# A change to a kernel

A Trainium2 kernel in raw Bass. Each change is traced through the code before it is run; then its result is given, and at the end why.

## The inputs

From the reference program:

~~~python
D_MODEL = 1024
BATCH = 1
SEQ = 1024
DEPTH = 1
CTX_LEN = 256
GRID_W = 64
D_MIX = D_MODEL
W_A = D_MIX // 4
W_B = D_MIX // 4
W_C = D_MIX // 4
W_D = D_MIX - W_A - W_B - W_C
MLSTM_HEADS = 4
MLSTM_HD = W_A // MLSTM_HEADS
MLSTM_CHUNK = 64
SGU_GROUPS = 4
SGU_GD = W_B // SGU_GROUPS
SGU_CHUNK = 128
CONV_WIDTH = 31
CONV_PAD = CONV_WIDTH // 2
S5_P = 16
S5_GROUPS = W_D // S5_P
S5_N = 64
D_FF = -(-8 * D_MODEL // (3 * 256)) * 256
ALPHA = (2 * DEPTH) ** 0.25
BETA = (8 * DEPTH) ** -0.25
LN_EPS = 1e-5
OFF_B = 4 * W_A + 4 * MLSTM_HEADS
OFF_C = OFF_B + 2 * W_B
OFF_D = OFF_C + 2 * W_C
P_IN = OFF_D + W_D
_first_inputs = first_inputs
_narrow_inputs = first_inputs
EPS = 1e-6
CONV_WIDTH_2 = 4
MIX_WIDTH = 2 * D_MODEL
ATT_HEAD_DIM = 64
ATT_WIDTH = MIX_WIDTH // 4
ATT_HEADS = ATT_WIDTH // ATT_HEAD_DIM
Q_BLOCK = 128
SSD_HEAD_DIM = 64
SSD_WIDTH = MIX_WIDTH // 2
SSD_HEADS = SSD_WIDTH // SSD_HEAD_DIM
SSD_GROUPS = 2
SSD_STATE = 128
SSD_CHUNK = 128
DT_MIN = 0.001
def setup_inputs(seed=0):
    out = dict(first_inputs(seed))
    for name, value in second_inputs(seed + 1).items():
        if name != "x":
            out[name + "_2"] = value
    return out
def setup_inputs(seed=0):
    import zlib
    import numpy as np
    out = dict(_drawn_inputs(seed))
    spreads = {}
    factors = {'s5_glu_b': 8.0,
     'norm_g_2': 6.458,
     'q_norm_g_2': 8.0,
     'k_norm_g_2': 8.0,
     'forget_b_2': 8.0,
     'ssd_conv_b_2': 64.0,
     'ssd_dt_bias_2': 2.919,
     'ssd_d_2': 200.0,
     'ssd_norm_g_2': 47.361,
     'lru_conv_b_2': 8.0,
     'lru_w_a_2': 6.585,
     'lru_b_a_2': 200.0,
     'lru_w_x_2': 3.319,
     'lru_b_x_2': 64.0}
    for name, (base, spread) in spreads.items():
        noise = np.random.default_rng([zlib.crc32(name.encode()), seed]).standard_normal(out[name].shape)
        drawn = base * np.exp(spread * noise) if base else spread * noise
        out[name] = jnp.asarray(drawn.astype(out[name].dtype))
    for name, factor in factors.items():
        out[name] = (out[name] * factor).astype(out[name].dtype)
    return out
~~~

## The kernel

This version passes the check below. Parts that the changes do not touch are left out, as marked.

~~~python
import math
from contextlib import ExitStack, contextmanager
import concourse.bass as bass
from concourse import mybir
P = 128
F32 = mybir.dt.float32
ALU = mybir.AluOpType
ACT = mybir.ActivationFunctionType
AX = mybir.AxisListType.X
PSB = 512
D = 1024
KT = D // P
# ... lines 13 to 37 left out
SSD_W, SSD_H, SSD_P, SSD_G, SSD_N, SSD_C = 1024, 16, 64, 2, 128, 128
# ... lines 39 to 374 left out
def stage_mlstm(nc, I, S):
# ... lines 376 to 403 left out
    with memory(S) as ctx:
        s = semaphores(nc, S, ctx, "ml", "kt ktc vs st stc rows dd m0 m1 scores w ahead states intra inter scaled sum dve"
# ... lines 406 to 409 left out
        with block_of(nc, S) as block:
            @block.tensor
            def _(pe):
# ... lines 413 to 468 left out
                mm.then_inc(s.st, 1)
                pe.wait_ge(s.ktc, 4)
                for i in range(NT):
# ... lines 472 to 480 left out
                    mm.then_inc(s.st, 1)
# ... lines 482 to 498 left out
            def _(pool):
                for n, i in enumerate(order):
                    if n >= 2:
                        pool.wait_ge(s.st, n - 1)
# ... lines 503 to 515 left out
            def _(act):
                def state(i):
                    act.wait_ge(s.st, i + 2)
                    nc.scalar.activation(PS[:, i, :, :, :].rearrange("p a d v -> p (a d v)"),
                                         pE[:, (i + 1) % 2, 0:4 * V1], ACT.Copy).then_inc(s.stc, 1)
                act.wait_ge(s.st, 1)
# ... lines 522 to 658 left out
def s5_views(S):
    A = S.arena
    V = Views()
    DT = 2 * KT
    NS = S5CC + S5C
# ... lines 664 to 681 left out
    V.st = [A.view(SV0 + i * DT * NS, DT, NS) for i in range(2)]
# ... lines 683 to 689 left out
def stage_front(nc, I, S):
    V = s5_views(S)
    A = S.arena
    DT, NS = 2 * KT, S5CC + S5C
# ... lines 694 to 746 left out
    st, mv, var = A.view(z, NT, 6), A.view(z + 48, NT, 2), A.view(z + 64, NT)
# ... lines 748 to 764 left out
    with memory(S) as ctx:
        s = semaphores(nc, S, ctx, "fr", "w0 w1 w2 w3 wt wd wk ws rows done free kept u ut h_d h_a wv0")
# ... lines 767 to 780 left out
        with block_of(nc, S) as block:
            @block.sync
            def _(sp):
# ... lines 784 to 796 left out
                sp.dma_start(S.kept[0], A.view(X0, TILE8)).then_inc(s.kept, 16)
# ... lines 798 to 1095 left out
            def _(dve):
# ... lines 1097 to 1125 left out
                def input_output_weights():
# ... lines 1127 to 1146 left out
                    dve.wait_ge(s.kept, 16)
# ... lines 1148 to 1263 left out
                def gating_norm():
# ... lines 1265 to 1267 left out
                    for i in range(NT):
                        o = nc.vector.bn_stats(st[:, i, :], S.sv[:, i, :])
                    step(o)
                    for i in range(NT):
                        o = nc.vector.bn_aggr(mv[:, i, :], st[:, i, :])
# ... lines 1273 to 1385 left out
def stage_s5(nc, I, S):
    V = s5_views(S)
    A = S.arena
    DT = 2 * KT
    NS = S5CC + S5C
# ... lines 1391 to 1398 left out
    st = A.view(SV0, 2, DT, NS)
# ... lines 1400 to 1411 left out
    with memory(S) as ctx:
# ... lines 1413 to 1418 left out
        with block_of(nc, S) as block:
# ... lines 1420 to 1443 left out
            def _(pe):
# ... lines 1445 to 1483 left out
                def outputs(half):
                    for i in range(4):
# ... lines 1486 to 1489 left out
                        for d in range(2):
# ... lines 1491 to 1493 left out
                            for ri in range(2):
                                for e in range(2):
                                    part = slice(64 * e, 64 * e + 64)
                                    mm = pe.matmul(o[e], st[part, ri, t, c0:c0 + S5C], ca[ri][part, t, first:first + P],
# ... lines 1498 to 1556 left out
            def _(dve):
                done = 0
                for n in range(0, DT, 2):
# ... lines 1560 to 1582 left out
                    for i in range(2):
                        dve.wait_ge(s.dve, done + 2 + i + 1)
                        nc.vector.tensor_tensor(w[i], g[i], tim[i], ALU.mult)
                        nc.vector.tensor_tensor(st[:, :, n + i, :], g[i], tre[i], ALU.mult).then_inc(s.dve, 1)
                    for i in range(2):
                        dve.wait_ge(s.dve, done + 4 + i + 1)
                        nc.vector.tensor_tensor(st[:, 0, n + i, :], st[:, 0, n + i, :], w[i][:, 1, :], ALU.add)
                        c = nc.vector.tensor_tensor(st[:, 1, n + i, :], st[:, 1, n + i, :], w[i][:, 0, :], ALU.subtract)
# ... lines 1591 to 1662 left out
def stage_back(nc, I, S):
# ... lines 1664 to 1700 left out
    kept_in = S.kept[0].rearrange("p (k t) -> p k t", t=T)
    kept = S.kept[1].rearrange("p (k t) -> p k t", t=T)
# ... lines 1703 to 1737 left out
    with ExitStack() as ctx:
# ... lines 1739 to 1760 left out
        with nc.Block() as block:
# ... lines 1762 to 1876 left out
            def _(pool):
# ... lines 1878 to 1933 left out
                for half in range(2):
# ... lines 1935 to 1937 left out
                    for g in range(2):
                        pool.wait_ge(s.final, KT * half + 4 * g + 4)
                        pool.dma_start(kept[:, 4 * g:4 * g + 4, cut[half]],
# ... lines 1941 to 2642 left out
def ssd_small(S):
    A = S.arena
    V = Views()
    V.dtok, V.dt, V.adt, V.et, V.e, V.ln, V.ww = (A.view(SM0 + 128 * i, NT, SSD_H) for i in range(7))
# ... lines 2647 to 2649 left out
class SsdProjection:
# ... lines 2651 to 2787 left out
    def scalar(self, act):
# ... lines 2789 to 2803 left out
        for x, q in enumerate(self.quarters):
# ... lines 2805 to 2822 left out
            if x == 2:
                act.wait_ge(s.sums, 1)
                for n, dst in enumerate((V.ea, V.ds, V.et)):
# ... lines 2826 to 3525 left out
                            a = query_columns(g, j)
                            for e in range(2):
                                dve.wait_ge(s.soft, 2 * k + e + 1)
                                b = pw[:, (2 * k + e) % 3, a:a + P]
                                nc.vector.tensor_tensor(b, b, early, ALU.add).then_inc(s.early, 1)
                        if j == 0 and n:
                            sums(n - 1)
                        if j == 0 and n >= 2:
                            reciprocals(n - 2)
                        if n == H - 1 and j == 4:
                            for a in range(2):
                                dve.wait_ge(s.fhi, a + 1)
                                nc.vector.tensor_tensor(W.part[:, 0, 1, a * T:(a + 1) * T], W.raw[0][:, a * T:(a + 1) * T],
                                                        W.part[:, 0, 0, a * T:(a + 1) * T].bitcast(F32), ALU.subtract)\
                                    .then_inc(s.flo, 1)
                reciprocals(H - 2)
                n, (p, g) = H - 1, halves[H - 1]
                dve.wait_ge(s.num, 2 * H)
                nc.vector.tensor_tensor(num[:, n % 2, :], num[:, n % 2, :], za[:, p, g * HALF:(g + 1) * HALF], ALU.mult)\
                    .then_inc(s.last, 1)
                dve.wait_ge(s.num, 2 * H + 2)
                nc.vector.reciprocal(inv[:, n % 2, :], inv[:, n % 2, :]).then_inc(s.inv, 1)
                dve.wait_ge(s.inv, 1)
                dve.wait_ge(s.last, 1)
                nc.vector.tensor_tensor(mix[:, p, g * HALF:(g + 1) * HALF], num[:, n % 2, :], inv[:, n % 2, :], ALU.mult)
def stage_ssd(nc, I, S):
    A = S.arena
    NC, HG = T // SSD_C, SSD_H // SSD_G
    zs = A.view(ZS0, NT, SSD_W)
    xt = A.view(XT0, NT, SSD_W)
    bt = A.view(BT0, NT, SSD_G * SSD_N)
    xc = A.view(XC0, 12, T)
    V = ssd_small(S)
    dt, adt, ea, ds, et, dsk = V.dt, V.adt, V.ea, V.ds, V.et, V.dsk
    at = XC0
    R = A.view(at, SSD_H, P)
    E = [A.view(at + 2048 * (1 + i), SSD_H, P) for i in range(2)]
    xds = A.view(at + 6144, SSD_W)
    st = A.view(at + 7168, SSD_W)
    yy = [A.view(YY0 + i * 1024, SSD_W) for i in range(2)]
    at = YY0 + 2048
    ident_r, early_r = S.ss_ident, S.ss_early
    diag = A.view(at + 256, 2, P)
    ms = A.view(M_SMALL + 256, NC, 2)
    eps = A.view(M_SMALL + 272, 2)
    assert at + 512 <= SM0
    bh = lambda v: v.unsqueeze(2).broadcast_to([P, SSD_H, SSD_P])
    hd = lambda v: v.rearrange("p (h d) -> p h d", d=SSD_P)
    flat = lambda v: v.rearrange("p a b -> p (a b)")
    gn, _ = COL["ssd_norm_g_2"]
    w = I["w_in_2"].rearrange("l (k p) n -> p (l k) n", p=P)
    S.lru_part = rounded(nc, S, "lj_first", XT0, 2, 2, T)
    lru_raw = [A.view(XT0 + (4 + i) * T, T) for i in range(2)]
    S.past_ssd = ExitStack()
    with memory(S) as ctx:
        v = semaphores(nc, S, ctx, "lv", "r0 r1 hi lo")
        S.ssd_sent = semaphores(nc, S, S.past_ssd, "sz", "sent")
        s = semaphores(nc, S, ctx, "ss", "consts R skip xdt xds G seg E M offs decayed added Y summed y_ok kept st_mm"
                                      " upd sq ms root inv diag turned outa outd")
        pa = S.lru_banks = psum(nc, S.past_ssd, "ss_a", 3, PSB)
        pg = psum(nc, ctx, "ss_g", PSB)
        pd = psum(nc, ctx, "ss_d", 2, PSB)
        po = psum(nc, ctx, "ss_o", 2, PSB)
        with block_of(nc, S) as block:
            @block.sync
            def _(sp):
                for c in range(NC):
                    if c in (4, 5):
                        sp.wait_ge(s.Y, c + 1)
                        sp.wait_ge(s.st_mm, c + 1)
                        sp.dma_start(lru_raw[c - 4].rearrange("p (k c) -> p k c", c=P),
                                     w[:, :, XL_OFF + (c - 4) * P:XL_OFF + (c - 3) * P]).then_inc((v.r0, v.r1)[c - 4], 16)
                    sp.wait_ge(s.outa, 4 * c + 4)
                    sp.wait_ge(s.outd, c + 1)
                    sp.dma_start(S.kept_mix[0][:, c * SSD_W:(c + 1) * SSD_W], zs[:, c, :]).then_inc(S.ssd_sent.sent, 16)
            @block.gpsimd
            def _(pool):
                for c in range(NC):
                    if c >= 2:
                        pool.wait_ge(s.sq, 2 * c - 2)
                    pool.tensor_tensor(hd(yy[c % 2]), hd(xt[:, c, :]), bh(dsk), ALU.mult).then_inc(s.skip, 1)
                    pool.wait_ge(s.skip, c + 1)
                    pool.tensor_tensor(hd(xt[:, c, :]), hd(xt[:, c, :]), bh(dt[:, c, :]), ALU.mult).then_inc(s.xdt, 1)
                    if c + 1 < NC:
                        pool.wait_ge(s.seg, 4 * c + 4)
                        pool.tensor_tensor(R, S.t_le.unsqueeze(1).broadcast_to([P, SSD_H, P]),
                                           adt[:, c + 1, :].unsqueeze(2).broadcast_to([P, SSD_H, P]), ALU.mult)\
                            .then_inc(s.R, 1)
                        pool.wait_ge(s.xdt, c + 1)
# ... lines 3615 to 3620 stand in the diff
                    tok = slice(c * P, (c + 1) * P)
                    if c:
                        pe.wait_ge(s.M, 2 * c)
                    for g in range(SSD_G):
                        mm = pe.matmul(pg[:, g * P:(g + 1) * P], xc[:, 8 + g, tok], xc[:, 10 + g, tok],
                                       start=True, stop=True)
                    mm.then_inc(s.G, 1)
                    if c:
                        pe.wait_ge(s.R, c)
                    for q in range(4):
                        u = 4 * c + q
                        if u >= 3:
                            pe.wait_ge(s.E, u - 2)
                        pe.matmul(pa[:, u % 3, :], S.t_gt, R[:, 4 * q:4 * q + 4, :].rearrange("p h l -> p (h l)"),
                                  start=True, stop=False)
                        pe.matmul(pa[:, u % 3, :].rearrange("p (h l) -> p h l", l=P), ident_r[:, :],
                                  early_r[:, :].unsqueeze(1).broadcast_to([P, 4, P]), start=False, stop=True)\
                            .then_inc(s.seg, 1)
                def turn(c):
                    pe.wait_ge(s.diag, 2 * c + 2)
                    for k in range(8):
                        t = pe.matmul(pd[:, k // 4, (k % 4) * P:(k % 4 + 1) * P], zs[:, c, k * P:(k + 1) * P],
                                      diag[:, k // 4, :], start=True, stop=True)
                    t.then_inc(s.turned, 1)
                decays(0)
                for c in range(NC):
                    tok = slice(c * P, (c + 1) * P)
                    if c:
                        pe.wait_ge(s.upd, c)
                        for g in range(SSD_G):
                            mm = pe.matmul(po[:, g, :], xc[:, 10 + g, tok], st[:, g * HALF:(g + 1) * HALF],
                                           start=True, stop=True)
                        mm.then_inc(s.offs, 1)
                    pe.wait_ge(s.xdt, c + 1)
                    if c >= 2:
                        pe.wait_ge(s.outa, 4 * c - 4)
                        pe.wait_ge(s.outd, c - 1)
                    for h in range(SSD_H):
                        if h % HG == 0:
                            pe.wait_ge(s.M, 2 * c + h // HG + 1)
                        o = pd[:, h // HG, (h % HG) * SSD_P:(h % HG + 1) * SSD_P]
                        mm = pe.matmul(o, E[c % 2][:, h, :], xt[:, c, h * SSD_P:(h + 1) * SSD_P], start=True, stop=True)
                    mm.then_inc(s.Y, 1)
                    if c == 0:
                        decays(1)
                    if c + 1 < NC:
                        pe.wait_ge(s.xds, c + 1)
                        if c:
                            pe.wait_ge(s.added, c)
                        for g in range(SSD_G):
                            mm = pe.matmul(po[:, g, :], bt[:, c, g * P:(g + 1) * P], xds[:, g * HALF:(g + 1) * HALF],
                                           start=True, stop=True)
                        mm.then_inc(s.st_mm, 1)
                    if c + 2 < NC:
                        decays(c + 2)
                    if 0 < c < NC - 1:
                        pe.wait_ge(s.y_ok, c + 1)
                        turn(c - 1)
                def lru_products(n, h, passes):
                    for a, b in passes:
                        for k in range(KT):
                            pe.matmul(pa[:, 2 * n + h, :], S.lru_part[:, n, a, k * P:(k + 1) * P],
                                      S.h2(b, k, h * HALF, HALF), start=(k == 0 and a == 0 and b == 0),
                                      stop=(k == KT - 1 and a == 1), skip_group_check=True)
                pe.wait_ge(s.E, 4 * NC)
                pe.wait_ge(v.hi, 1)
                lru_products(0, 0, THREE[:2])
                pe.wait_ge(s.y_ok, NC)
                turn(NC - 2)
                pe.wait_ge(v.lo, 1)
                lru_products(0, 0, THREE[2:])
                lru_products(0, 1, THREE[:1])
                pe.wait_ge(s.outa, 4 * NC - 4)
                pe.wait_ge(s.outd, NC - 1)
                turn(NC - 1)
                lru_products(0, 1, THREE[1:])
                pe.wait_ge(v.lo, 2)
                lru_products(1, 0, THREE)
            @block.scalar
            def _(act):
                def decays(c):
                    for q in range(4):
                        u = 4 * c + q
                        act.wait_ge(s.seg, u + 1)
                        if c >= 2:
                            act.wait_ge(s.Y, c - 1)
                        nc.scalar.activation(E[c % 2][:, 4 * q:4 * q + 4, :],
                                             pa[:, u % 3, :].rearrange("p (h l) -> p h l", l=P), ACT.Exp)\
                            .then_inc(s.E, 1)
                def out(c):
                    act.wait_ge(s.turned, c + 1)
                    for k in range(4):
                        nc.scalar.activation(zs[:, c, k * P:(k + 1) * P], pd[:, 0, k * P:(k + 1) * P], ACT.Copy,
                                             scale=S.cols[:, gn + k:gn + k + 1]).then_inc(s.outa, 1)
                def root(c):
                    act.wait_ge(s.ms, c + 1)
                    nc.scalar.activation(ms[:, c, :], ms[:, c, :], ACT.Sqrt).then_inc(s.root, 1)
                decays(0)
                decays(1)
                for c in range(NC):
                    if c + 2 < NC:
                        decays(c + 2)
                    for g in range(2):
                        act.wait_ge(s.y_ok, c + 1)
                        nc.scalar.activation(yy[c % 2][:, g * HALF:(g + 1) * HALF], zs[:, c, g * HALF:(g + 1) * HALF],
                                             ACT.Square, accum_out=ms[:, c, g:g + 1]).then_inc(s.sq, 1)
                    if 0 < c < NC - 1:
                        out(c - 1)
                    if c == NC - 2:
                        for n in range(2):
                            act.wait_ge((v.r0, v.r1)[n], 16)
                            nc.scalar.activation(S.lru_part[:, n, 0, :], lru_raw[n], ACT.Copy).then_inc(v.hi, 1)
                    root(c)
                out(NC - 2)
                out(NC - 1)
            @block.vector
            def _(dve):
                nc.vector.memset(eps, EPS).then_inc(s.consts, 1)
                def products(c):
                    dve.wait_ge(s.G, c + 1)
                    for g in range(SSD_G):
                        dve.wait_ge(s.E, 4 * c + 2 * g + 2)
                        e = E[c % 2][:, g * HG:(g + 1) * HG, :]
                        nc.vector.tensor_tensor(e, e, pg[:, g * P:(g + 1) * P].unsqueeze(1).broadcast_to([P, HG, P]),
                                                ALU.mult).then_inc(s.M, 1)
                def norm(c):
                    dve.wait_ge(s.root, c + 1)
                    nc.vector.reciprocal(ms[:, c, :], ms[:, c, :]).then_inc(s.inv, 1)
                    dve.wait_ge(s.inv, c + 1)
                    if c:
                        dve.wait_ge(s.turned, c)
                    for g in range(2):
                        nc.vector.tensor_tensor(diag[:, g, :], S.ident, ms[:, c, g:g + 1].broadcast_to([P, P]), ALU.mult)\
                            .then_inc(s.diag, 1)
                def out(c):
                    dve.wait_ge(s.turned, c + 1)
                    nc.vector.tensor_tensor(zs[:, c, HALF:].rearrange("p (k t) -> p k t", t=P),
                                            pd[:, 1, :].rearrange("p (k t) -> p k t", t=P),
                                            S.cols[:, gn + 4:gn + 8].unsqueeze(2).broadcast_to([P, 4, P]), ALU.mult)\
                        .then_inc(s.outd, 1)
                def mean(c):
                    dve.wait_ge(s.sq, 2 * c + 2)
                    if c == 0:
                        dve.wait_ge(s.consts, 1)
                    nc.vector.scalar_tensor_tensor(out=ms[:, c, :], in0=ms[:, c, :], scalar=1.0 / HALF, in1=eps,
                                                   op0=ALU.mult, op1=ALU.add).then_inc(s.ms, 1)
                products(0)
                for c in range(NC):
                    y = yy[c % 2]
                    if 0 < c < NC - 1:
                        products(c + 1)
                    if c >= 2:
                        out(c - 2)
                    if c:
                        mean(c - 1)
                    dve.wait_ge(s.skip, c + 1)
                    if c:
                        dve.wait_ge(s.offs, c)
                        nc.vector.tensor_tensor(hd(flat(po[:, :, :])), hd(flat(po[:, :, :])), bh(ea[:, c, :]), ALU.mult)\
# ... lines 3780 to 3787 stand in the diff
                    nc.vector.tensor_tensor(flat(pd[:, :, :]), flat(pd[:, :, :]), y, ALU.add).then_inc(s.summed, 1)
                    dve.wait_ge(s.summed, c + 1)
                    nc.vector.tensor_tensor(zs[:, c, :], flat(pd[:, :, :]), zs[:, c, :], ALU.mult).then_inc(s.y_ok, 1)
                    if c == 0:
                        products(1)
                    if c + 1 < NC:
                        dve.wait_ge(s.st_mm, c + 1)
                        if c:
                            dve.wait_ge(s.kept, c)
                            k = nc.vector.tensor_tensor(st, st, flat(po[:, :, :]), ALU.add)
                        else:
                            k = nc.vector.tensor_copy(st, flat(po[:, :, :]))
                        k.then_inc(s.upd, 1)
                def lru_lo(n):
                    dve.wait_ge(v.hi, n + 1)
                    nc.vector.tensor_tensor(S.lru_part[:, n, 1, :], lru_raw[n], S.lru_part[:, n, 0, :].bitcast(F32),
                                            ALU.subtract).then_inc(v.lo, 1)
                lru_lo(0)
                mean(NC - 1)
                norm(NC - 1)
                out(NC - 2)
                lru_lo(1)
                out(NC - 1)
def stage_out(nc, I, S):
    A = S.arena
    w = I["w_out_2"].rearrange("l (k p) n -> p (l k) n", p=P)
    HI = [rounded(nc, S, f"fo_hi{i}", Z0 + 4 * i * T, 4, T) for i in range(4)]
    LO = [rounded(nc, S, f"fo_lo{i}", H0 + 4 * i * T, 4, T) for i in range(4)]
    W = S.w_fo
    x2 = [A.view(C0 + i * T, T) for i in range(2)]
    r = A.view(W.end, T)
    ot = [A.view(Z0 + 16 * T + i * T, NT, P) for i in range(2)]
    assert W.end + T <= SIZE and FX0 >= Z0 + 18 * T
    kept = S.kept[1].rearrange("p (k t) -> p k t", t=T)
    out = S.out.rearrange("b (i p) f -> p (b i) f", p=P)
    parts = [("quarters", 0, i) for i in range(4)] + [("tiles", q // 4, q % 4) for q in range(8, 16)] + \
        [("quarters", 1, i) for i in range(4)]
    def ready(k, h):
        return (k - 4) // 2 + 1 + 12 * h if 4 <= k < 12 else 5 + k if k < 4 else k - 3
    def part_at(v, kind, i):
        return v[:, :, i * 2 * P:(i + 1) * 2 * P] if kind == "quarters" else v[:, i, :]
    def moving(v, k, h):
        if k < 4 or k >= 12:
            return v[2 if k < 4 else 3][:, k % 4, h * HALF:(h + 1) * HALF]
        return v[h][:, :, (k - 4) * P:(k - 3) * P]
    order = list(range(4, 12)) + list(range(4)) + list(range(12, 16))
    with memory(S) as ctx:
        s = semaphores(nc, S, ctx, "fo", "r0 r1 hi lo lru mhi mlo done x0 x1 sum turned copied o0 o1")
        ps = psum(nc, ctx, "fo_ps", 4, PSB)
        pt = psum(nc, ctx, "fo_t", 4, PSB)
        raw, xs, sent = (s.r0, s.r1), (s.x0, s.x1), (s.o0, s.o1)
        with block_of(nc, S) as block:
            @block.sync
            def _(sp):
                def load(n):
                    if n > 2:
                        sp.wait_ge(s.lo, n - 2)
                    sp.dma_start(W.raw_of(n, MT, P), w[:, :, n * P:(n + 1) * P]).then_inc(raw[n % 2], 16)
                sp.dma_start(A.view(ML0, 4 * T), S.kept_mix[1]).then_inc(s.lru, 16)
                for n in range(KT):
                    if n >= 2:
                        load(n)
                        sp.wait_ge(s.sum, 2 * n - 2)
                    sp.dma_start(x2[n % 2], kept[:, n, :]).then_inc(xs[n % 2], 16)
                    if n >= 2:
                        sp.wait_ge(s.copied, 2 * n - 2)
                        sp.dma_start(out[:, :, (n - 2) * P:(n - 1) * P], ot[n % 2]).then_inc(sent[n % 2], 16)
                for n in range(KT, KT + 2):
                    sp.wait_ge(s.copied, 2 * n - 2)
                    sp.dma_start(out[:, :, (n - 2) * P:(n - 1) * P], ot[n % 2]).then_inc(sent[n % 2], 16)
                for n in range(2):
                    sp.wait_ge(sent[n], 16 * KT // 2)
            @block.tensor
            def _(pe):
                def turn(n):
                    pe.wait_ge(s.sum, 2 * n + 2)
                    if n >= 2:
                        pe.wait_ge(s.copied, 2 * n - 2)
                    for i in range(NT):
                        t = pe.transpose(pt[:, 2 * (n % 2) + i // 4, (i % 4) * P:(i % 4 + 1) * P], r[:, i * P:(i + 1) * P],
# ... lines 3868 to 3945 left out
def build(nc, I, out, upto=99, dumps=()):
    used_semaphores[0] = 0
    with ExitStack() as ctx:
# ... lines 3949 to 3971 left out
        S.kept = [nc.dram_tensor(f"kept_{i}", (P, TILE8), F32, kind="Internal").ap() for i in range(2)]
# ... lines 3973 to 4014 left out
~~~

## The check

Each version is built for the chip and then run in the instruction-level simulator with its race detector on. The run must end, and the outputs must be finite and agree with the reference within bounds. A version can fail by a data race, a semaphore race, a deadlock, NaN or inf, wrong values, a read of memory that it has not written, or a refusal by the build. The simulator fills memory that was never written with NaN and refuses most reads of bytes that still belong to an earlier tile.

## Change 1, to the kernel above

~~~diff
--- before.py
+++ after.py
@@ -3615,6 +3615,10 @@
                         if c:
                             pool.wait_ge(s.st_mm, c)
                         pool.tensor_tensor(hd(xds), hd(xt[:, c, :]), bh(ds[:, c, :]), ALU.mult).then_inc(s.xds, 1)
+                        if c:
+                            pool.wait_ge(s.offs, c)
+                            pool.wait_ge(s.upd, c)
+                            pool.tensor_tensor(hd(st), hd(st), bh(et[:, c, :]), ALU.mult).then_inc(s.kept, 1)
             @block.tensor
             def _(pe):
                 def decays(c):
@@ -3780,8 +3784,6 @@
                             .then_inc(s.decayed, 1)
                         dve.wait_ge(s.decayed, c)
                         nc.vector.tensor_tensor(y, y, flat(po[:, :, :]), ALU.add).then_inc(s.added, 1)
-                        if c + 1 < NC:
-                            nc.vector.tensor_tensor(hd(st), hd(st), bh(et[:, c, :]), ALU.mult).then_inc(s.kept, 1)
                         norm(c - 1)
                         dve.wait_ge(s.added, c)
                     dve.wait_ge(s.Y, c + 1)
~~~

### Trace

1. The hunks.
 - Hunk 1, `_(pool)` in `stage_ssd`: inside `if c + 1 < NC`, for c >= 1, it adds waits on `s.offs` and `s.upd` at c, then an in-place multiply of `st` by `et[:, c, :]` that increments `s.kept`.
 - Hunk 2, `_(dve)`: it removes the same multiply, with its `s.kept` increment, from between the `s.added` increment and `norm(c - 1)`.

2. Operand legality. `st` is `A.view(at + 7168, SSD_W)` and `et` is `V.et`, both arena views in SBUF, so the Trainium skill's PSUM page, under which GpSimd may touch no PSUM, is respected. `hd(st)` is [128, 16, 64], and `bh(et[:, c, :])` broadcasts [128, 16] to the same shape. The neighbouring Pool line multiplies `hd(xt[:, c, :])` by `bh(dt[:, c, :])` with the same form and sizes. `et` is bound by `dt, adt, ea, ds, et, dsk = ...` in the enclosing function, before the closures. It is filled in `SsdProjection.scalar` (`V.ea, V.ds, V.et`), in an earlier block. Pool already reads `ds` of that same loop. The lines ending that stage are not printed, but no new kind of crossing is introduced.

3. Semaphore counts, NC = 8. Pool increments `s.kept` at c = 1..6, six times. DVE waits `dve.wait_ge(s.kept, c)` under `if c + 1 < NC` and `if c`, so at 1..6. The removed increment had the same guards. Only Pool increments it now, one per trip, and increment c+1 waits for `s.upd` at c+1, which follows DVE's wait on kept c. No wait can be met by a different increment.

4. Does Pool overwrite `st` while PE still reads it? PE's trip c does `pe.wait_ge(s.upd, c)`, two matmuls reading `st`, and `mm.then_inc(s.offs, 1)` on the second. The tensor-engine page states that matmuls start and complete in program order, so that increment covers both reads. At c = 1 `offs` reaches 1, at c = 4 it reaches 4, at c = 6 it reaches 6; Pool's `pool.wait_ge(s.offs, c)` matches each. The write-after-read is closed.

5. Does Pool read a complete `st`? At c = 1 the writer is `tensor_copy(st, ...)` in DVE's trip 0, with `k.then_inc(s.upd, 1)` giving 1. At c = 4 the writer is DVE's add in trip 3, giving 4. `pool.wait_ge(s.upd, c)` covers both. Afterwards DVE's `tensor_tensor(st, st, po, ALU.add)` waits for kept c, and the next PE read waits for `upd` c+1. Writers alternate DVE, Pool, DVE with a semaphore at each handover. Trip 7 has no decay and only PE's read, behind `upd` 7.

6. Bytes beside `st`: it spans XC0+7168 to XC0+8192, and `xc[:, 8 + g]` begins at XC0+8192. `xds` ends at 7168. Consecutive Pool operations therefore do not overlap with the new one, and each partition's `st` is handled by one Q7 core, so the cross-core staleness warning does not apply.

7. Can the extra Pool waits form a cycle? Pool trip c needs `offs` c and `upd` c.
 - `upd` c comes from DVE trip c-1: it needs `st_mm` c, hence `xds` c from Pool trip c-1, and kept c-1, also from Pool trip c-1.
 - `offs` c lies at the head of PE trip c, after PE trip c-1's `decays(c + 1)`, which waits `s.R` at c+1. Pool trip c issues that R before the new waits.
 - That R waits `seg` 4c+4, from `decays(c)`, earlier on PE.
 - PE trip c-1 also ends with `turn(c - 2)`, behind `y_ok` c and `diag` 2c-2, both from DVE trip c-1 or earlier; `norm(c - 2)` there needs `root` c-1, after ACT's squares for c-2.
 - ACT's `decays(c)` precedes those squares and needs only segments already issued.
 With c = 1: R 2, `xds` 2, then `offs` 1 and `upd` 1, the latter from DVE trip 0. With c = 6: R 7, then `offs` 6, `upd` 6. Nothing requires Pool trip c+1. No cycle.

8. What the removed DVE line left behind. Its neighbours are the add into `y` (`s.added`) and `norm(c - 1)`, which touches `ms` and `diag` behind `s.root`. `y` is next used after `dve.wait_ge(s.added, c)`. No same-engine dependency relied on the removed instruction as a spacer. `po` in the add into `st` is still behind `s.st_mm`.

9. Later Pool work is delayed, but `yy` reuse still waits `s.sq`, and the DMA into `lru_raw` waits `s.Y` and `s.st_mm`, which follow `xds`. Values are the same product in the same place of the recurrence.

10. Weighing: no fault found. The riskiest new access is Pool's write of `st` against PE's `offs` matmuls, closed by `pool.wait_ge(s.offs, c)`. The forecast is a pass.

Verdict before the run: it passes the check (chance of passing: 95 in 100).

### Result

The version passed the check.

## Why change 1 passed

A near version deadlocked:

~~~text
DeadlockException: Deadlock detected!
simulate(): machine quiescent with 7 timeline(s) still parked — deadlock:
  Core 0: PL waits for PE, PE waits for PL.
  Core 0: PL is stuck at I-13067 (EventSemaphore, just before kernel.py:3612): ss_offs (Sem217) is 0 and must be >= 1. PE I-13207 (Matmult, kernel.py:3655) would add 1, but comes 10 instructions after I-13193, where PE is stuck; 6 more instructions would add to it.
  Core 0: PE is stuck at I-13193 (EventSemaphore, just before kernel.py:3638): ss_R (Sem130) is 1 and must be >= 2. PL I-13070 (TensorTensor, kernel.py:3615) would add 1, but comes 2 instructions after I-13067, where PL is stuck; 5 more instructions would add to it.
[cut]
~~~

From that version to this one:

~~~diff
--- before.py
+++ after.py
@@ -3607,8 +3607,4 @@
                     pool.wait_ge(s.skip, c + 1)
                     pool.tensor_tensor(hd(xt[:, c, :]), hd(xt[:, c, :]), bh(dt[:, c, :]), ALU.mult).then_inc(s.xdt, 1)
-                    if 0 < c < NC - 1:
-                        pool.wait_ge(s.offs, c)
-                        pool.wait_ge(s.upd, c)
-                        pool.tensor_tensor(hd(st), hd(st), bh(et[:, c, :]), ALU.mult).then_inc(s.kept, 1)
                     if c + 1 < NC:
                         pool.wait_ge(s.seg, 4 * c + 4)
@@ -3620,4 +3616,8 @@
                             pool.wait_ge(s.st_mm, c)
                         pool.tensor_tensor(hd(xds), hd(xt[:, c, :]), bh(ds[:, c, :]), ALU.mult).then_inc(s.xds, 1)
+                        if c:
+                            pool.wait_ge(s.offs, c)
+                            pool.wait_ge(s.upd, c)
+                            pool.tensor_tensor(hd(st), hd(st), bh(et[:, c, :]), ALU.mult).then_inc(s.kept, 1)
             @block.tensor
             def _(pe):
~~~

It could most easily have broken through a cycle between Pool and the tensor engine. PE reaches the matmuls that increment `s.offs` for trip c only after `decays(c + 1)` of trip c-1, and that runs `pe.wait_ge(s.R, c)` with its own argument, so it needs `s.R` at c+1. Pool supplies that R in trip c. Here the new `pool.wait_ge(s.offs, c)` stands after the R and `xds` multiplies, so R 2 is already issued when Pool waits for `offs` 1.

The near version had the decay before the `if c + 1 < NC` block. Its message shows exactly that cycle: PL at I-13067 wants `ss_offs` of 1, PE at I-13193 wants `ss_R` of 2, and the R increment I-13070 comes after PL's stop. The differing lines only move the decay past R and `xds`.

The rule comes from the code and the message: each queue runs in order, so a wait must not precede an increment its partner needs before meeting that wait.

The data hazards close too. `offs` follows PE's last read of `st` (the tensor-engine page states matmuls complete in program order), `upd` follows DVE's write, and `kept` holds DVE's next add. The simulator pass settles nothing about the chip beyond that reasoning.

The trace in hindsight. Step 7 decided it: "Pool trip c issues that R before the new waits". The near version's message confirms that order.

False in step 7: ACT's `decays(c)` "needs only segments already issued". For c >= 2 it also runs `act.wait_ge(s.Y, c - 1)`. That Y comes from PE trip c-2, before the waits at issue, so no cycle follows.

False in step 9: "`s.Y` and `s.st_mm`, which follow `xds`". PE increments `s.Y` before `pe.wait_ge(s.xds, c + 1)`; only `s.st_mm` follows that multiply, which suffices.

Step 2's account of `et` rests on left-out lines; the pass settles that doubt for the simulator. The counts six, `offs` 6, R 7 and `diag` 2c-2 recount correctly.

To carry over. When work with waits moves to another in-order queue, check that every increment the partner engine needs before meeting those waits is issued ahead of them on the new queue, as R is here.
